# A change to a kernel

A Trainium2 kernel in raw Bass. Each change is traced through the code before it is run; then its result is given, and at the end why.

## The inputs

From the reference program:

~~~python
D_MODEL = 1024
BATCH = 1
SEQ = 256
DEPTH = 1
DEC_BATCH = 8
DEC_SEQ = 16
PAST_LEN = 128
CHUNK = 64
D_RNN = D_MODEL
N_LRU_BLOCKS = 16
LRU_BLOCK = D_RNN // N_LRU_BLOCKS
CONV_WIDTH = 4
LRU_C = 8.0
MLP_CHUNK = 128
N_MLP_GROUPS = 4
MLP_GROUP_DIM = D_MODEL // 8
D_MLP = N_MLP_GROUPS * MLP_GROUP_DIM
SPLITS = (D_RNN, 2 * D_RNN, 2 * D_RNN + D_MLP, 2 * D_RNN + 2 * D_MLP, 2 * D_RNN + 2 * D_MLP + D_MODEL)
N_IN = 2 * D_RNN + 2 * D_MLP + 2 * D_MODEL
N_EXPERTS = 32
TOP_K = 4
D_EXPERT = D_MODEL
SWIGLU_LIMIT = 7.0
SWIGLU_ALPHA = 1.702
MOE_BLOCK = 128
RMS_EPS = 1e-6
LN_EPS = 1e-5
kernel_name = "hawk_gmlp_moe_streaming_step"
_drawn_inputs = setup_inputs
def setup_inputs(seed: int = 0) -> dict:
    key = jax.random.key(seed)
    ks = iter(jax.random.split(key, 40))
    def nrm(shape, scale):
        return jax.random.normal(next(ks), shape, jnp.float32) * scale
    u_a = jax.random.uniform(next(ks), (DEPTH, D_RNN), jnp.float32, minval=0.9, maxval=0.999)
    return {
        "x_prompt": nrm((BATCH, SEQ, D_MODEL), 1.0),
        "x_sample": nrm((DEC_BATCH, DEC_SEQ, D_MODEL), 1.0),
        "state_conv": nrm((DEPTH, DEC_BATCH, CONV_WIDTH - 1, D_RNN), 1.0),
        "state_h": nrm((DEPTH, DEC_BATCH, D_RNN), 0.5),
        "norm1_g": 1.0 + nrm((DEPTH, D_MODEL), 0.02),
        "w_in": nrm((DEPTH, D_MODEL, N_IN), D_MODEL ** -0.5),
        "conv_w": nrm((DEPTH, CONV_WIDTH, D_RNN), CONV_WIDTH ** -0.5),
        "conv_b": nrm((DEPTH, D_RNN), 0.01),
        "w_rg": nrm((DEPTH, N_LRU_BLOCKS, LRU_BLOCK, LRU_BLOCK), LRU_BLOCK ** -0.5),
        "b_rg": nrm((DEPTH, D_RNN), 0.01),
        "w_ig": nrm((DEPTH, N_LRU_BLOCKS, LRU_BLOCK, LRU_BLOCK), LRU_BLOCK ** -0.5),
        "b_ig": nrm((DEPTH, D_RNN), 0.01),
        "lru_lambda": jnp.log(u_a) - jnp.log1p(-u_a),
        "ln_v_g": 1.0 + nrm((DEPTH, D_MLP), 0.02),
        "ln_v_b": nrm((DEPTH, D_MLP), 0.01),
        "w_s": nrm((DEPTH, N_MLP_GROUPS, MLP_CHUNK, MLP_CHUNK), MLP_CHUNK ** -0.5),
        "b_s": 1.0 + nrm((DEPTH, N_MLP_GROUPS, MLP_CHUNK), 0.1),
        "w_proj_a": nrm((DEPTH, D_RNN, D_MODEL), D_RNN ** -0.5),
        "w_proj_b": nrm((DEPTH, D_MLP, D_MODEL), D_MLP ** -0.5),
        "w_out": nrm((DEPTH, D_MODEL, D_MODEL), D_MODEL ** -0.5),
        "norm2_g": 1.0 + nrm((DEPTH, D_MODEL), 0.02),
        "w_router": nrm((DEPTH, D_MODEL, N_EXPERTS), D_MODEL ** -0.5),
        "b_router": nrm((DEPTH, N_EXPERTS), 0.01),
        "w_gate_up": nrm((DEPTH, N_EXPERTS, D_MODEL, 2 * D_EXPERT), D_MODEL ** -0.5),
        "b_gate_up": nrm((DEPTH, N_EXPERTS, 2 * D_EXPERT), 0.01),
        "w_down": nrm((DEPTH, N_EXPERTS, D_EXPERT, D_MODEL), D_EXPERT ** -0.5),
        "b_down": nrm((DEPTH, N_EXPERTS, D_MODEL), 0.01),
        "final_norm_g": 1.0 + nrm((D_MODEL,), 0.02),
    }
def setup_inputs(seed=0):
    import zlib
    import numpy as np
    out = dict(_drawn_inputs(seed))
    spreads = {}
    factors = {'b_rg': 23.801,
     'b_ig': 15.854,
     'ln_v_g': 2.831,
     'ln_v_b': 4.607,
     'b_gate_up': 8.0,
     'b_down': 8.0,
     'final_norm_g': 9.685}
    for name, (base, spread) in spreads.items():
        noise = np.random.default_rng([zlib.crc32(name.encode()), seed]).standard_normal(out[name].shape)
        drawn = base * np.exp(spread * noise) if base else spread * noise
        out[name] = __import__('jax').numpy.asarray(drawn.astype(out[name].dtype))
    for name, factor in factors.items():
        out[name] = (out[name] * factor).astype(out[name].dtype)
    return out
~~~

## The kernel

This version passes the check below. Parts that the changes do not touch are left out, as marked.

~~~python
from contextlib import ExitStack
import concourse.bass as bass
from concourse import mybir
ALU = mybir.AluOpType
ACT = mybir.ActivationFunctionType
F32 = mybir.dt.float32
F32R = mybir.dt.float32r
BF16 = mybir.dt.bfloat16
I32 = mybir.dt.int32
U32 = mybir.dt.uint32
AX_X = mybir.AxisListType.X
P = 128
D = 1024
CB = D // P
# ... lines 15 to 23 left out
NE = 32
TOPK = 4
LIMIT, ALPHA = 7.0, 1.702
RMS_EPS, LN_EPS = 1e-6, 1e-5
KB = 4
UC = 512
# ... lines 30 to 36 stand in the diff
Z_U = 2
PB_U = Z_U + 2 * NZ
# ... lines 39 to 45 stand in the diff
UNITS = ([((0, 1), PAIR)] + [(r, PAIR) for r in PAIR_RANKS[0:3]] + [((WIDE_RANK, NARROW_RANK), WIDE), (SOLO_RANKS[0:1], SOLO)]
         + [(r, PAIR) for r in PAIR_RANKS[3:7]] + [(SOLO_RANKS[1:2], SOLO)] + [(r, PAIR) for r in PAIR_RANKS[7:13]])
NU = len(UNITS)
LAST = NU - 1
LOADS = [EXP_U * sum(len(r) for r, _ in UNITS[:i_]) for i_ in range(NU + 1)]
OVER_STEP = 2 * SLOTS
OVER_SLOTS = tuple((LOADS[LAST] + m_) % RINGS for m_ in range(EXP_U))
OVER_ROWS = 5
OVER_GROUP = 8
OVER_GROUPS = -(-(T * TOPK // (SLOTS + 1)) // OVER_GROUP)
OVER_N = OVER_GROUP * OVER_GROUPS + 1
COMBINE_BANKS = (4, 6, 4)
def strips(shape):
    w = NE if shape is WIDE else SLOTS
    owner = [x for width, x in shape for _ in range(width // w)]
    return [(w * i, w, x) for i, x in enumerate(owner)]
# ... lines 62 to 67 left out
def hawk_gmlp_moe_streaming_step(
    nc, x_prompt, x_sample, state_conv, state_h, norm1_g, w_in, conv_w, conv_b, w_rg, b_rg, w_ig, b_ig,
    lru_lambda, ln_v_g, ln_v_b, w_s, b_s, w_proj_a, w_proj_b, w_out, norm2_g, w_router, b_router,
    w_gate_up, b_gate_up, w_down, b_down, final_norm_g,
    y_prompt, y_sample, new_conv_prompt, new_h_prompt, new_conv_sample, new_h_sample, new_v_sample,
):
    base = (nc.sbuf_base + 31) // 32 * 32
    with ExitStack() as ctx:
        def at(name, offset, shape, dt=F32):
            return nc.alloc_sbuf_tensor_at(name, shape, dt, offset=base + offset)
        def sem(name):
            return ctx.enter_context(nc.semaphore(name))
# ... lines 80 to 86 stand in the diff
        lru_a = at("lru_a", 81920, [P, CB // 2, T])
        wst = at("wst", 88064, [P, 2, MG, P])
        lng = at("lng", 92160, [P, DM])
        lnb = at("lnb", 79872, [P, DM])
        bsb = at("bsb", 71680, [P, MG, P])
        tmp = at("tmp", 94208, [P, CB // 2, T])
        state_out = at("state_out", 102400, [36, D])
        act_h = at("act_h", 102400, [P, CB, T], F32R)
        act_l = at("act_l", 114688, [P, CB, T], F32R)
        xt = at("xt", 102400, [P, CB, P])
        g1 = at("g1", 106496, [P, 2, UC])
        u1 = at("u1", 110592, [P, 2, UC])
        out_h = at("out_h", 106496, [P, D], F32R)
        out_l = at("out_l", 110592, [P, D], F32R)
# ... lines 101 to 106 left out
        xs = at("xs", 151552, [P, TT, D])
        bias_hl = at("bias_hl", 114688, [2 * NE, 2 * D], F32R)
        bdn = at("bdn", 184320, [3 * NE, D])
        bdn_hl = at("bdn_hl", 122880, [3 * NE, D], F32R)
        gate_b = at("gate_b", 163840, [P, CB, T])
        ws_raw = at("ws_raw", 163840, [P, 2, MG, P])
        state_in = at("state_in", 172032, [32, D])
# ... lines 114 to 126 left out
        ranked = at("ranked", 110592, [1, NE, NE])
# ... lines 128 to 130 left out
        bias_raw = at("bias_raw", 176128, [2 * NE, 2 * D])
# ... lines 132 to 134 left out
        y = at("y", 189440, [P, TT, D])
        lruw = at("lruw", 201728, [P, 2, CB, P])
        fnb = at("fnb", 205824, [P, D])
# ... lines 138 to 142 left out
        small = at("small", 211488, [P, 320])
# ... lines 144 to 147 left out
        h0 = small[:, 0:64].rearrange("p (c b) -> p c b", b=ST)
        st8 = small[:, 64:128]
# ... lines 150 to 174 left out
        over_v = at("over_v", 188416, [1, 3 * NE])
        xn2 = at("xn2", 126976, [P, TT, D])
        squares = at("squares", 201728, [P, D])
        squares3 = at("squares3", 126976, [P, 2, UC])
        lam8 = small[:, 128:152]
        bn = small[:, 152:170].rearrange("p (t k) -> p t k", k=6)
# ... lines 181 to 193 stand in the diff
        squared, rstd_in, rstd_out, xs_ready = sem("squared"), sem("rstd_in"), sem("rstd_out"), sem("xs_ready")
        rows_turned, rows_copied, xs_turned, xn_high, xn_ready = (
            sem("rows_turned"), sem("rows_copied"), sem("xs_turned"), sem("xn_high"), sem("xn_ready"))
        lam_in, lam_exp, lam_ln_in, lam_ln, lam_ready = (
            sem("lam_in"), sem("lam_exp"), sem("lam_ln_in"), sem("lam_ln"), sem("lam_ready"))
        z_ready, z_evac, conv_done = sem("z_ready"), sem("z_evac"), sem("conv_done")
        gates_mm, gates_read, decay_ready, mult_in, mult_ready, lru_ready, scanned = (
            sem("gates_mm"), sem("gates_read"), sem("decay_ready"), sem("mult_in"), sem("mult_ready"),
            sem("lru_ready"), sem("scanned"))
        vmix_read = sem("vmix_read")
        v_mm, v_read, ln_in, ln_out, v_ready = sem("v_mm"), sem("v_read"), sem("ln_in"), sem("ln_out"), sem("v_ready")
        ws_turned, ws_ready, vmix_mm, yb_ready = sem("ws_turned"), sem("ws_ready"), sem("vmix_mm"), sem("yb_ready")
        pb_mm, pb_read, pa_mm, mrg_ready, wo_mm, y_ready = (
            sem("pb_mm"), sem("pb_read"), sem("pa_mm"), sem("mrg_ready"), sem("wo_mm"), sem("y_ready"))
        st_packed, st_turned, st_ready = sem("st_packed"), sem("st_turned"), sem("st_ready")
        sq2, r2_in, r2_out, xn2_ready, y_turned, yt_ready, wr_loaded, wr_ready = (
            sem("sq2"), sem("r2_in"), sem("r2_out"), sem("xn2_ready"), sem("y_turned"), sem("yt_ready"),
            sem("wr_loaded"), sem("wr_ready"))
        logits_mm, top_ready, top_exp, mask_ready, pos_mm, post_mm, gat3_ready, gtab_ready = (
            sem("logits_mm"), sem("top_ready"), sem("top_exp"), sem("mask_ready"), sem("pos_mm"),
            sem("post_mm"), sem("gat3_ready"), sem("gtab_ready"))
        quarters_mm, quarters_ready = sem("quarters_mm"), sem("quarters_ready")
        gat_ready = sem("gat_ready")
        pick_ready, pick_used, sel_ready, sel_used = (
            sem("pick_ready"), sem("pick_used"), sem("sel_ready"), sem("sel_used"))
        order_ready, table_ready, column_ready, column_seen = (
            sem("order_ready"), sem("table_ready"), sem("column_ready"), sem("column_seen"))
        gathered, xt_ready, tg_ready, pick_tg_ready, out_ready, combined, y_added, gcol_ready = (
            sem("gathered"), sem("xt_ready"), sem("tg_ready"), sem("pick_tg_ready"), sem("out_ready"), sem("combined"),
            sem("y_added"), sem("gcol_ready"))
        wexp_used, gu_mm, clipped, up_clipped, silu_done, act_ready, act_turned, act_t_high, act_t_low = (
            sem("wexp_used"), sem("gu_mm"), sem("clipped"), sem("up_clipped"), sem("silu_done"), sem("act_ready"),
            sem("act_turned"), sem("act_t_high"), sem("act_t_low"))
        out_high, gate_ready = sem("out_high"), sem("gate_ready")
        r3_mean = sem("r3_mean")
        last_mm, last_high, last_low, last_combined, last_added = (
            sem("last_mm"), sem("last_high"), sem("last_low"), sem("last_combined"), sem("last_added"))
        sq3, r3_in, r3_out, out_final, stored = (
            sem("sq3"), sem("r3_in"), sem("r3_out"), [sem(f"out_final{t}") for t in range(TT)], sem("stored"))
# ... lines 233 to 240 stand in the diff
                return win[n % 2][:, :, c * UC:(c + 1) * UC]
            if n < PA_U:
                c = n - PB_U
                return wpb[0][:, :, c * UC:(c + 1) * UC]
# ... lines 245 to 253 stand in the diff
            if i < parts - 1:
                eng.wait_ge(ready, (parts - 1) * k + i + 1)
            else:
                eng.wait_ge(unit_used, unit + 1)
        samp_pad = xpad[:, :, PADP:].rearrange("p c (b j) -> p c b j", j=PADS)
        block = ctx.enter_context(nc.Block())
        @block.sync
        def _(sp):
# ... lines 262 to 264 left out
            for r, a in ((G1_R, norm1_g), (CBIAS_R, conv_b), (BRG_R, b_rg), (BIG_R, b_ig), (LAM_R, lru_lambda), (N2_R, norm2_g)):
# ... lines 266 to 269 left out
            def load_expert(n):
                sp.dma_start(exp_slot(n), exp_unit(n % 2, n // 2)).then_inc(exp_landed[n], 16)
            for n in range(MIX_U):
                if n >= MIX_RING:
                    sp.wait_ge(low_done, n - MIX_RING + 1)
                sp.dma_start(raw[:, n % MIX_RING], mix_unit(n)).then_inc(mix_landed[n % MIX_RING], 16)
# ... lines 276 to 318 stand in the diff
            for it in range(1, LAST):
                load_pass(LOADS[it], 0, ranked(it), lambda n: RINGS)
            sp.wait_ge(table_ready, 1)
            groups_on = sp.value_load(cnt_i[0:1, 0:1], min_val=0, max_val=OVER_GROUPS)
            with sp.Fori(0, OVER_GROUPS) as a:
                with sp.If(a < groups_on):
                    for b in range(OVER_GROUP):
# ... lines 326 to 332 stand in the diff
                sp.dma_start(dst, y[:, t, :]).then_inc(stored, 16)
            sp.wait_ge(stored, 8 * 16)
        @block.gpsimd
        def _(pool):
            step = [0]
            def link(ins):
# ... lines 339 to 352 left out
            for k, w in enumerate((w_rg, w_ig)):
# ... lines 354 to 373 left out
            link(pool.affine_select(out=onehot[:], in_=onehot[:], compare_op=ALU.not_equal, fill=1.0, base=-NE,
                                    pattern=[[-1, NE]], channel_multiplier=1))
            link(pool.affine_select(out=onehot[:], in_=onehot[:], compare_op=ALU.not_equal, fill=1.0, base=-2 * NE,
                                    pattern=[[-1, NE]], channel_multiplier=1))
            pool.affine_select(out=onehot[:], in_=onehot[:], compare_op=ALU.not_equal, fill=1.0, base=-3 * NE,
                               pattern=[[-1, NE]], channel_multiplier=1).then_inc(const_ready, 1)
# ... lines 380 to 385 stand in the diff
            pool.wait_ge(mrg_ready, CB)
            pool.dma_start(wr[:], w_router.rearrange("o (c p) e -> p (o c) e", p=P)).then_inc(wr_loaded, 16)
            for k in range(3):
                pool.dma_start(bdn[k * NE:(k + 1) * NE, :], b_down.rearrange("o e n -> (o e) n")).then_inc(late_loaded, 16)
            pool.wait_ge(const_ready, 5)
            link(pool.iota(iota_p[:], pattern=[[1, P]], base=int(FAR), channel_multiplier=0, allow_small_or_imprecise_dtypes=True))
# ... lines 392 to 403 left out
            def one_column(it, table, a):
                pool.wait_ge(pick_used, it)
                pool.tensor_copy(pos_e[:, :, 0:1], table[:, :, bass.ds(a, 1)]).then_inc(column_ready, 1)
            def two_columns(it, a, b):
                pool.wait_ge(pick_used, it)
                pool.tensor_copy(pos_e[:, :, 0:1], pos_q[:, :, bass.ds(a, 1)])
                pool.tensor_copy(pos_e[:, :, 1:2], pos_q[:, :, bass.ds(b, 1)]).then_inc(column_ready, 1)
            def gates_and_bias(it, a, b, split):
                pool.tensor_copy(gcol[:, :, 0:1, :], gtab[:, :, bass.ds(a, 1), :])
                pool.tensor_copy(gcol[:, :, 1:2, :], gtab[:, :, bass.ds(b, 1), :]).then_inc(gcol_ready, 1)
                pool.wait_ge(sel_used, it)
                pool.tensor_copy(sel[:, 0:split], onehot[0:2 * NE, bass.ds(a, 1)].broadcast_to([2 * NE, split]))
                pool.tensor_copy(sel[:, split:P], onehot[0:2 * NE, bass.ds(b, 1)].broadcast_to([2 * NE, P - split])).then_inc(sel_ready, 1)
            def prepare(it, unit):
                ranks, shape = UNITS[unit]
                ids = [pool.value_load(order_i[0:1, r:r + 1], min_val=0, max_val=NE - 1) for r in ranks]
                if len(ids) == 2:
                    two_columns(it, ids[0], ids[1])
                else:
                    one_column(it, pos_q, ids[0])
                picks(it, shape)
                gates_and_bias(it, ids[0], ids[-1], min(shape[0][0], 96))
# ... lines 426 to 429 left out
            for it in range(1, LAST):
                prepare(it, it)
            pool.wait_ge(table_ready, 1)
            groups_on = pool.value_load(cnt_i[0:1, 0:1], min_val=0, max_val=OVER_GROUPS)
            with pool.Fori(0, OVER_GROUPS) as a:
                with pool.If(a < groups_on):
                    for b in range(OVER_GROUP):
                        r, it = a * OVER_GROUP + b, a * OVER_GROUP + (LAST + b)
                        q = pool.value_load(over_q[0:1, bass.ds(r, 1)], min_val=0, max_val=3 * NE)
                        e = pool.value_load(over_e[0:1, bass.ds(r, 1)], min_val=0, max_val=NE - 1)
# ... lines 440 to 443 left out
            prepare(groups_on * OVER_GROUP + LAST, LAST)
        @block.scalar
        def _(act):
            def high(n):
                act.wait_ge(mix_landed[n % MIX_RING], 16 * (n // MIX_RING + 1))
                if n >= MIX_SPLIT:
                    act.wait_ge(unit_used, n - MIX_SPLIT + 1)
                act.activation(split_h[:, n % MIX_SPLIT], raw[:, n % MIX_RING], ACT.Copy).then_inc(high_done, 1)
# ... lines 452 to 459 left out
            for c in range(CB):
                act.wait_ge(xs_turned, c + 1)
                act.activation(act_h[:, c, :], ps[:, c, 0:T], ACT.Identity, scale=cols[:, G1_R + c:G1_R + c + 1]).then_inc(xn_high, 1)
# ... lines 463 to 468 left out
            def evacuate(c):
                for b in range(4):
                    wait_part(act, z_ready, 4, c, b, Z_U + 2 * c + 1)
                    src = ps[:, 4 * (c % 3 % 2) + b, 0:T]
                    if c < 2:
# ... lines 474 to 476 left out
                        continue
# ... lines 478 to 480 left out
            def sigmoids(hf):
                for k, (dst, r) in enumerate(((lru_r, BRG_R), (lru_i, BIG_R))):
# ... lines 483 to 490 left out
            def decays(hf):
                act.wait_ge(lam_ready, 1)
                act.wait_ge(gates_read, 2 * hf + 1)
                for b in range(4):
                    act.activation(lru_a[:, b], lru_r[:, b], ACT.Exp, scale=st8[:, 48 + 4 * hf + b:49 + 4 * hf + b])
                for b in range(4):
                    i_ = act.activation(lru_r[:, b], lru_r[:, b], ACT.Tanh, scale=st8[:, 56 + 4 * hf + b:57 + 4 * hf + b])
# ... lines 498 to 517 left out
            for n in range(PB_U + 3, MIX_U):
                high(n)
            act.preload_act_table(ACT.Sqrt)
            def square(k, t):
                n = TT * k + t
                act.wait_ge(y_ready, n + 1)
                if n >= 2:
                    act.wait_ge(sq2, n - 1)
                act.activation(squares[:, UC * (n % 2):UC * (n % 2) + UC], y[:, t, UC * k:UC * k + UC], ACT.Square,
                               accum_out=rt[:, 48 + n:49 + n]).then_inc(sq2, 1)
            def evacuate_turned(k, t):
                act.wait_ge(y_turned, TT * k + t + 1)
# ... lines 530 to 536 stand in the diff
                evacuate_turned(0, t)
            square(1, 0)
            evacuate_turned(1, 0)
            square(1, 1)
            act.wait_ge(r2_in, 1)
            act.activation(rt[:, 8:10], rt[:, 4:6], ACT.Sqrt).then_inc(r2_out, 1)
            evacuate_turned(1, 1)
            act.wait_ge(quarters_mm, 1)
            act.activation(logits_q[:], ps[:, 3, 0:T], ACT.Copy).then_inc(quarters_ready, 1)
            act.wait_ge(unit_used, MIX_U)
# ... lines 547 to 550 left out
            act.activation(rt[:, 10:11], rt[:, 6:7], ACT.Sqrt).then_inc(r2_out, 1)
# ... lines 552 to 555 left out
            act.wait_ge(top_ready, TT)
            for t in range(TT):
                i_ = act.activation(ex[:, t], lg[:, t], ACT.Exp, bias=rt[:, 16 + t:17 + t])
            i_.then_inc(top_exp, 1)
            act.preload_act_table(ACT.Silu)
            def evacuate_tokens(it, halves_):
# ... lines 562 to 568 stand in the diff
                    act.wait_ge(clipped, it * 2 + (j + 1))
                    act.activation(g1[:, j], g1[:, j], ACT.Silu, scale=ALPHA).then_inc(silu_done, 1)
                if last:
                    act.preload_act_table(ACT.Sqrt)
                else:
                    evacuate_tokens(it + 1, (0,))
                act.wait_ge(act_turned, it * 2 + 1)
                act.activation(act_t[:, 0:4, :].rearrange("p c s -> p (c s)"), ps[:, 0, :], ACT.Copy).then_inc(act_t_high, 1)
                if not last:
                    evacuate_tokens(it + 1, (1,))
                act.wait_ge(gate_ready, it + 1)
                if last:
                    for c in range(2):
                        act.wait_ge(last_mm, c + 1)
                        act.activation(out_h[:, UC * c:UC * c + UC], ps[:, 6 + c, :], ACT.Copy, scale=gate_now[:, 0:1]).then_inc(last_high, 1)
                    return
# ... lines 585 to 590 stand in the diff
            act.wait_ge(table_ready, 1)
            groups_on = act.value_load(cnt_i[0:1, 0:1], min_val=0, max_val=OVER_GROUPS)
            with act.Fori(0, OVER_GROUPS) as a:
                with act.If(a < groups_on):
                    for b in range(OVER_GROUP):
                        experts_pass(a * OVER_GROUP + (LAST + b), a * (OVER_GROUP * EXP_U) + (LOADS[LAST] + b * EXP_U), 1, False)
                act.nop()
            experts_pass(groups_on * OVER_GROUP + LAST, groups_on * (OVER_GROUP * EXP_U) + LOADS[LAST], len(UNITS[LAST][0]), True)
            for n in range(2 * TT):
# ... lines 600 to 603 left out
                act.activation(squares3[:, n % 2], y[:, t, UC * c:UC * c + UC], ACT.Square, accum_out=rt[:, 32 + n:33 + n]).then_inc(sq3, 1)
            for ts in (slice(0, 2), slice(2, 3)):
                act.wait_ge(r3_in, 1 if ts.start == 0 else 2)
                act.activation(rt[:, 40 + ts.start:40 + ts.stop], rt[:, 44 + ts.start:44 + ts.stop], ACT.Sqrt).then_inc(r3_out, 1)
        @block.vector
        def _(dve):
# ... lines 610 to 614 left out
            def low(n):
                dve.wait_ge(high_done, n + 1)
                dve.tensor_tensor(split_l[:, n % MIX_SPLIT], raw[:, n % MIX_RING],
                                  split_h[:, n % MIX_SPLIT].bitcast(F32), ALU.subtract).then_inc(low_done, 1)
            dve.wait_ge(squared, TT)
            link(dve.tensor_scalar(st8[:, 4:4 + TT], st8[:, 0:TT], 1.0 / D, RMS_EPS, ALU.mult, ALU.add))
# ... lines 621 to 626 left out
            dve.tensor_copy(n2c, ps[:, 0, N2_R:ROWS])
# ... lines 628 to 672 left out
            def lru(hf):
                cs = slice(4 * hf, 4 * hf + 4)
# ... lines 675 to 694 left out
            def lru_split(hf):
                cs = slice(4 * hf, 4 * hf + 4)
                dve.wait_ge(unit_used, PB_U)
# ... lines 698 to 760 left out
            for k in range(2):
                for b in range(4):
                    c = 4 * k + b
                    wait_part(dve, pa_mm, 4, k, b, PA_U + 2 * k + 1)
# ... lines 765 to 775 left out
            def add_mix(k, t):
                wait_part(dve, wo_mm, TT, k, t, WO_U + 2 * k + 1)
                dve.tensor_tensor(y[:, t, UC * k:UC * k + UC], y[:, t, UC * k:UC * k + UC], ps[:, 4 * (1 - k) + t, :],
                                  ALU.add).then_inc(y_ready, 1)
            def mean_square(ts, squared_parts, done):
                n, m = ts.start, ts.stop
                dve.wait_ge(sq2, squared_parts)
                link(dve.tensor_tensor(rt[:, n:m], rt[:, 48 + n:48 + m], rt[:, 48 + TT + n:48 + TT + m], ALU.add))
                link(dve.tensor_scalar(rt[:, 4 + n:4 + m], rt[:, n:m], 1.0 / D, RMS_EPS, ALU.mult, ALU.add))
                dve.reciprocal(rt[:, 4 + n:4 + m], rt[:, 4 + n:4 + m]).then_inc(r2_in, 1)
            def top_four(t):
                dve.wait_ge(r2_out, 1 if t < 2 else 2)
                dve.wait_ge(logits_mm, t + 1)
                link(dve.scalar_tensor_tensor(out=lg[:, t], in0=ps[:, LOGIT_BANKS[t], 0:NE], scalar=rt[:, 8 + t:9 + t], in1=brb[:],
# ... lines 790 to 794 left out
                dve.tensor_scalar(rt[:, 16 + t:17 + t], mx[:, t, 0:1], -1.0, None, ALU.mult).then_inc(top_ready, 1)
# ... lines 796 to 803 left out
            dve.tensor_tensor(wr[:], wr[:], n2c.unsqueeze(2).broadcast_to([P, CB, NE]), ALU.mult).then_inc(wr_ready, 1)
# ... lines 805 to 809 left out
            mean_square(slice(0, 2), TT + 2, 1)
# ... lines 811 to 817 left out
            mean_square(slice(2, 3), 2 * TT, 2)
# ... lines 819 to 834 left out
            link(dve.tensor_reduce(rt[:, 20:20 + TT], ex[:], AX_X, ALU.add))
            link(dve.reciprocal(rt[:, 24:24 + TT], rt[:, 20:20 + TT]))
            link(dve.tensor_tensor(gat[:], ex[:], rt[:, 24:24 + TT].unsqueeze(2).broadcast_to([P, TT, NE]), ALU.mult))
# ... lines 838 to 847 left out
            def split_of(unit):
                return 96 if UNITS[unit][1] is WIDE else SLOTS
# ... lines 850 to 861 left out
            link(dve.tensor_tensor(ranked[:], rank[0:1].unsqueeze(1).broadcast_to([1, NE, NE]),
                                   iota_s[0:1, 0:NE].unsqueeze(2).broadcast_to([1, NE, NE]), ALU.is_equal))
            link(dve.tensor_tensor(ranked[:], ranked[:], iota_s[0:1, 0:NE].unsqueeze(1).broadcast_to([1, NE, NE]), ALU.mult))
            link(dve.tensor_reduce(order_f[:], ranked[:], AX_X, ALU.add))
            dve.tensor_copy(order_i[:], order_f[:]).then_inc(order_ready, 1)
            def over_counts():
# ... lines 868 to 882 left out
                link(dve.scalar_tensor_tensor(out=groups[:], in0=iota_s[0:1, 0:OVER_GROUPS], scalar=float(OVER_GROUP),
# ... lines 884 to 888 left out
            def over_tables(row):
                    flat_found = found[:].rearrange("p j e -> p (j e)")
                    for dst, idx in ((over_q, iota_s[0:1, 1:3 * NE + 1].unsqueeze(1).broadcast_to([1, OVER_ROWS, 3 * NE])),
# ... lines 892 to 894 left out
                        flat = over_eq[:] if dst is over_q else over_eq[:].rearrange("p n (j e) -> p (n j) e", e=NE)
# ... lines 896 to 898 left out
                        if dst is over_q or row + OVER_ROWS < OVER_N:
# ... lines 900 to 906 left out
            def experts_pass(it, used, loads, split, table_row=None):
                for t in range(TT):
                    add_to_tokens(it, t)
                if table_row is not None:
                    over_tables(table_row)
                for j in range(2):
# ... lines 913 to 919 stand in the diff
                    dve.wait_ge(silu_done, it * 2 + (j + 1))
                    dve.scalar_tensor_tensor(out=u1[:, j], in0=u1[:, j], scalar=1.0, in1=g1[:, j],
                                             op0=ALU.add, op1=ALU.mult).then_inc(act_ready, 1)
                dve.wait_ge(act_turned, it * 2 + 2)
                dve.tensor_copy(act_t[:, 4:8, :].rearrange("p c s -> p (c s)"), ps[:, 1, :]).then_inc(act_t_low, 1)
# ... lines 925 to 927 left out
                if not split:
                    dve.wait_ge(gate_ready, it + 1)
                    for c in range(2):
                        dve.wait_ge(last_high, c + 1)
                        dve.scalar_tensor_tensor(out=out_l[:, UC * c:UC * c + UC], in0=ps[:, 6 + c, :], scalar=gate_now[:, 0:1],
                                                 in1=out_h[:, UC * c:UC * c + UC].bitcast(F32), op0=ALU.mult, op1=ALU.subtract).then_inc(last_low, 1)
# ... lines 934 to 939 left out
            for it in range(LAST):
                table_row = OVER_ROWS * (it - 1) if 0 < it <= OVER_N // OVER_ROWS else None
                experts_pass(it, LOADS[it], len(UNITS[it][0]), split_of(it + 1), table_row)
                if it == 0:
                    over_counts()
            groups_on = dve.value_load(cnt_i[0:1, 0:1], min_val=0, max_val=OVER_GROUPS)
            with dve.Fori(0, OVER_GROUPS) as a:
                with dve.If(a < groups_on):
                    for b in range(OVER_GROUP):
                        experts_pass(a * OVER_GROUP + (LAST + b), a * (OVER_GROUP * EXP_U) + (LOADS[LAST] + b * EXP_U), 1, SLOTS)
                dve.nop()
            last = groups_on * OVER_GROUP + LAST
            experts_pass(last, groups_on * (OVER_GROUP * EXP_U) + LOADS[LAST], len(UNITS[LAST][0]), None)
            dve.wait_ge(y_added, last * TT + TT)
            for n in range(2 * TT):
                c, t = n // TT, n % TT
                dve.wait_ge(last_combined, n + 1)
                dve.tensor_tensor(y[:, t, UC * c:UC * c + UC], y[:, t, UC * c:UC * c + UC], ps[:, 2 * t + c, :], ALU.add).then_inc(last_added, 1)
            for ts in (slice(0, 2), slice(2, 3)):
                n, m = ts.start, ts.stop
                dve.wait_ge(sq3, TT + m)
                link(dve.tensor_tensor(rt[:, 44 + n:44 + m], rt[:, 32 + n:32 + m], rt[:, 32 + TT + n:32 + TT + m], ALU.add))
                link(dve.tensor_scalar(rt[:, 44 + n:44 + m], rt[:, 44 + n:44 + m], 1.0 / D, RMS_EPS, ALU.mult, ALU.add))
                dve.reciprocal(rt[:, 44 + n:44 + m], rt[:, 44 + n:44 + m]).then_inc(r3_in, 1)
            dve.wait_ge(fnb_loaded, 16)
            for t, roots in ((0, 1), (1, 1), (2, 2)):
                dve.wait_ge(r3_out, roots)
                dve.scalar_tensor_tensor(out=y[:, t, :], in0=y[:, t, :], scalar=rt[:, 40 + t:41 + t], in1=fnb[:],
                                         op0=ALU.mult, op1=ALU.mult).then_inc(out_final[t], 1)
        @block.tensor
        def _(pe):
# ... lines 971 to 995 left out
            def channel_unit(slot, k_blocks, bank, act_hl, start, stop, ready=None, before=None):
                x_h, x_l = act_hl
                for b in range(4):
                    if before:
                        before(b)
                    for j in range(KB):
                        cols_ = slice(b * P, (b + 1) * P)
                        i_ = three(ps[:, bank + b, 0:T], split_h[:, slot, j, cols_], split_l[:, slot, j, cols_],
                                   x_h[:, k_blocks + j, :], x_l[:, k_blocks + j, :], start and j == 0, stop and j == KB - 1)
                    if b == 3:
                        i_.then_inc(unit_used, 1)
                    elif ready:
                        i_.then_inc(ready, 1)
            for h in range(2):
                pe.wait_ge(xn_ready, 4 * (h + 1))
                pe.wait_ge(low_done, h + 1)
                for t in range(TT):
                    for j in range(KB):
                        ts_ = slice(t * P, (t + 1) * P)
                        i_ = three(ps[:, t, :], act_h[:, KB * h + j, ts_], act_l[:, KB * h + j, ts_],
                                   split_h[:, h, j, :], split_l[:, h, j, :], h == 0 and j == 0, h == 1 and j == KB - 1)
                    if t == TT - 1:
                        i_.then_inc(unit_used, 1)
                    elif h:
                        i_.then_inc(v_mm, 1)
            def z_chunk(c, c_in_group, low_needed, bank_wait):
                for h in range(2):
                    pe.wait_ge(low_done, low_needed + (h + 1))
# ... lines 1024 to 1058 left out
            for k in range(2):
                pe.wait_ge(low_done, PB_U + k + 1)
                pe.wait_ge(z_evac, 4 * (9 + k))
                channel_unit((PB_U + k) % MIX_SPLIT, 0, 4 * (1 - k), (yb_h, yb_l), True, True, pb_mm)
            for k in range(2):
                for h in range(2):
                    n = PA_U + 2 * k + h
                    pe.wait_ge(lru_ready, h + 1)
                    pe.wait_ge(low_done, n + 1)
                    channel_unit(n % MIX_SPLIT, KB * h, 4 * (1 - k), (act_h, act_l), h == 0, h == 1, pa_mm if h else None,
                                 (lambda b: pe.wait_ge(pb_read, 4 * k + b + 1)) if h == 0 else None)
            def mix_tokens(k, h, t, js=range(KB)):
                n = WO_U + 2 * k + h
                pe.wait_ge(low_done, n + 1)
                pe.wait_ge(mrg_ready, 4 * (h + 1))
                for j in js:
                    ts_ = slice(t * P, (t + 1) * P)
# ... lines 1076 to 1078 left out
                if js[-1] == KB - 1:
                    if t == TT - 1:
                        i_.then_inc(unit_used, 1)
                    elif h:
                        i_.then_inc(wo_mm, 1)
            def turn_tokens(k, t):
# ... lines 1085 to 1087 left out
                for c in range(4):
                    i_ = pe.transpose(ps[:, 4 + t, c * P:(c + 1) * P], y[:, t, UC * k + c * P:UC * k + (c + 1) * P], ident[:])
# ... lines 1090 to 1140 left out
            pe.wait_ge(xn2_ready, TT)
            def gather(it):
                pe.wait_ge(pick_ready, it + 1)
                for c in range(CB):
                    for t in range(TT):
                        i_ = pe.matmul(ps[:, 4 + c // 4, c % 4 * P:(c % 4 + 1) * P], xn2[:, t, c * P:(c + 1) * P],
# ... lines 1147 to 1155 left out
            def combine(it, t):
                for k in range(2):
                    o = ps[:, COMBINE_BANKS[t] + k, :]
                    pe.matmul(o, pick_tg[:, t * P:(t + 1) * P], out_h[:, UC * k:UC * k + UC], start=True, stop=False)
                    i_ = pe.matmul(o, pick_tg[:, t * P:(t + 1) * P], out_l[:, UC * k:UC * k + UC], start=False, stop=True)
                i_.then_inc(combined, 1)
            def down_bias(t):
                for k in range(2):
                    i_ = pe.matmul(ps[:, COMBINE_BANKS[t] + k, :], gat_t[:, t * P:(t + 1) * P], bdn_hl[:, UC * k:UC * k + UC], start=True, stop=True)
# ... lines 1165 to 1173 left out
                    if t == 2:
                        pe.wait_ge(y_added, it * TT + 1)
                    if first:
                        down_bias(t)
                    else:
                        combine(it - 1, t)
# ... lines 1180 to 1186 stand in the diff
                def landed(n):
                    slot, turn_ = (unit + n) % RINGS, (unit + n) // RINGS + 1
                    pe.wait_ge(exp_landed[slot], later * 16 + 16 * turn_ if later is not None and slot in OVER_SLOTS else 16 * turn_)
                pe.wait_ge(tg_ready, it + 1)
                pe.wait_ge(sel_ready, it + 1)
                for b in range(4):
                    i_ = pe.matmul(ps[:, b, :], sel[:], bias_hl[:, UC * b:UC * b + UC], start=True, stop=False)
# ... lines 1194 to 1208 stand in the diff
                        add_up(it, first, (2,))
                if not last:
                    pe.wait_ge(y_added, it * TT + TT)
                    gather(it + 1)
                turn(it, 0)
                turn(it, 1)
                if not last:
# ... lines 1216 to 1236 stand in the diff
            pe.wait_ge(gat3_ready, 1)
            for t in range(TT):
                i_ = pe.transpose(ps[0:3 * NE, 6, t * P:(t + 1) * P], gat3[:, t].rearrange("p k e -> p (k e)"), ident[:])
            i_.then_inc(post_mm, 1)
            for it in range(LAST):
                experts_pass(it, LOADS[it], None, len(UNITS[it][0]), UNITS[it][1], it == 0, False)
            pe.wait_ge(table_ready, 1)
            groups_on = pe.value_load(cnt_i[0:1, 0:1], min_val=0, max_val=OVER_GROUPS)
            with pe.Fori(0, OVER_GROUPS) as a:
                with pe.If(a < groups_on):
                    for b in range(OVER_GROUP):
                        experts_pass(a * OVER_GROUP + (LAST + b), LOADS[LAST], a * OVER_GROUP + b, 1, SOLO, False, False)
                pe.nop()
            done = groups_on * OVER_GROUP + (LAST + 1)
            experts_pass(groups_on * OVER_GROUP + LAST, LOADS[LAST], groups_on * OVER_GROUP, len(UNITS[LAST][0]), UNITS[LAST][1], False, True)
            pe.wait_ge(pick_tg_ready, done)
            pe.wait_ge(y_added, done * TT)
            for c in range(2):
                pe.wait_ge(last_low, c + 1)
                for t in range(TT):
                    o = ps[:, 2 * t + c, :]
                    pe.matmul(o, pick_tg[:, t * P:(t + 1) * P], out_h[:, UC * c:UC * c + UC], start=True, stop=False)
                    pe.matmul(o, pick_tg[:, t * P:(t + 1) * P], out_l[:, UC * c:UC * c + UC], start=False, stop=True).then_inc(last_combined, 1)
_INS = ['x_prompt', 'x_sample', 'state_conv', 'state_h', 'norm1_g', 'w_in', 'conv_w', 'conv_b', 'w_rg', 'b_rg',
        'w_ig', 'b_ig', 'lru_lambda', 'ln_v_g', 'ln_v_b', 'w_s', 'b_s', 'w_proj_a', 'w_proj_b', 'w_out', 'norm2_g',
        'w_router', 'b_router', 'w_gate_up', 'b_gate_up', 'w_down', 'b_down', 'final_norm_g']
_OUTS = [((1, SEQ, D), 'float32'), ((ST, SF, D), 'float32'), ((1, 1, CW - 1, D), 'float32'), ((1, 1, D), 'float32'),
         ((1, ST, CW - 1, D), 'float32'), ((1, ST, D), 'float32'), ((1, ST, SF, DM), 'float32')]
def kernel(**inputs):
# ... lines 1266 to 1275 left out
    for i, (shape, dtype) in enumerate(_OUTS):
# ... lines 1277 to 1281 left out
~~~

## The check

Each version is built for the chip and then run in the instruction-level simulator with its race detector on. The run must end, and the outputs must be finite and agree with the reference within bounds. A version can fail by a data race, a semaphore race, a deadlock, NaN or inf, wrong values, a read of memory that it has not written, or a refusal by the build. The simulator fills memory that was never written with NaN and refuses most reads of bytes that still belong to an earlier tile.

## Change 1, to the kernel above

~~~diff
--- before.py
+++ after.py
@@ -30,7 +30,7 @@
 MIX_RING = 2
 MIX_SPLIT = 3
 SLOTS = 64
-RING_AT = (65536, 73728, 81920, 90112, 155648, 163840, 49152, 57344, 0, 24576, 8192, 32768, 16384, 40960, 139264, 147456)
+RING_AT = (65536, 81920, 155648, 49152, 0, 16384, 32768, 139264)
 RINGS = len(RING_AT)
 IN_CHUNKS = [5, 0, 1, 2, 3, 4, 6, 7, 8, 9]
 NZ = len(IN_CHUNKS) - 1
@@ -39,7 +39,8 @@
 PA_U = PB_U + 2
 WO_U = PA_U + 4
 MIX_U = WO_U + 4
-EXP_U = 12
+GU_U, DN_U = 4, 2
+EXP_U = GU_U + DN_U
 WIDE_RANK, NARROW_RANK, SOLO_RANKS = 2, NE - 1, (3, 4)
 PAIR_RANKS = [(r, r + 1) for r in range(5, NE - 1, 2)]
 PAIR, SOLO, WIDE = ((64, 0), (64, 1)), ((128, 0),), ((96, 0), (32, 1))
@@ -80,7 +81,7 @@
         split_h = at("split_h", 0, [P, MIX_SPLIT, KB, UC], F32R)
         split_l = at("split_l", 24576, [P, MIX_SPLIT, KB, UC], F32R)
         raw = at("raw", 49152, [P, MIX_RING, KB, UC])
-        wexp = [at(f"wexp{i}", offset, [P, 2 * D]) for i, offset in enumerate(RING_AT)]
+        wexp = [at(f"wexp{i}", offset, [P, 4 * D]) for i, offset in enumerate(RING_AT)]
         x_in = at("x_in", 126976, [P, TT, D])
         lru_r = at("lru_r", 65536, [P, CB // 2, T])
         lru_i = at("lru_i", 73728, [P, CB // 2, T])
@@ -181,13 +182,15 @@
         bnm = small[:, 170:176].rearrange("p (t k) -> p t k", k=2)
         rt = small[:, 192:256]
         n2c = small[:, 256:264]
+        n2p = small[:, 264:272]
         ps = ctx.enter_context(nc.psum_tensor("ps", [P, 8, 512], F32))
         x_loaded, rows_loaded = [sem(f"x_loaded{t}") for t in range(TT)], sem("rows_loaded")
         lruw_loaded, ws_loaded, ln_loaded = sem("lruw_loaded"), sem("ws_loaded"), sem("ln_loaded")
         late_loaded, y_loaded, bias_loaded = sem("late_loaded"), sem("y_loaded"), sem("bias_loaded")
-        fnb_loaded = sem("fnb_loaded")
+        fnb_loaded, n2p_loaded = sem("fnb_loaded"), sem("n2p_loaded")
         mix_landed = [sem(f"mix_landed{i}") for i in range(MIX_RING)]
         exp_landed = [sem(f"exp_landed{i}") for i in range(RINGS)]
+        last_landed = [sem(f"last_landed{x}") for x in range(2)]
         high_done, low_done, unit_used = sem("high_done"), sem("low_done"), sem("unit_used")
         const_ready, pool_step, dve_step = sem("const_ready"), sem("pool_step"), sem("dve_step")
         zeroed = sem("zeroed")
@@ -233,8 +236,8 @@
         def halves(w):
             return w.rearrange("o (h j p) n -> (o h) p j n", j=KB, p=P)
         win, wpa, wpb, wout = halves(w_in), halves(w_proj_a), halves(w_proj_b), halves(w_out)
-        wgu = w_gate_up.rearrange("o e (k p) n -> (o e) k p n", p=P)
-        wdn = w_down.rearrange("o e (m p k) n -> (o e) m p (k n)", k=2, p=P)
+        wgu = w_gate_up.rearrange("o e (m p k) n -> (o e) m p (k n)", k=2, p=P)
+        wdn = w_down.rearrange("o e (m p k) n -> (o e) m p (k n)", k=4, p=P)
         def mix_unit(n):
             if n < PB_U:
                 c = IN_CHUNKS[n // 2]
@@ -245,9 +248,9 @@
             w, m = (wpa, n - PA_U) if n < WO_U else (wout, n - WO_U)
             return w[m % 2][:, :, m // 2 * UC:(m // 2 + 1) * UC]
         def exp_unit(e, m):
-            if m < CB:
+            if m < GU_U:
                 return wgu[bass.ds(e, 1), m].rearrange("o p n -> (o p) n")
-            return wdn[bass.ds(e, 1), m - CB].rearrange("o p n -> (o p) n")
+            return wdn[bass.ds(e, 1), m - GU_U].rearrange("o p n -> (o p) n")
         def exp_slot(unit):
             return wexp[unit % RINGS][:]
         def wait_part(eng, ready, parts, k, i, unit):
@@ -276,43 +279,39 @@
                 if n == PA_U:
                     sp.wait_ge(v_ready, 1)
                     sp.dma_start(new_v_sample.rearrange("o b s d -> (o b s) d"), v[:, 2, :]).then_inc(stored, 16)
-                if n in (PA_U + 1, PA_U + 3, PA_U + 5, PA_U + 7):
+                if n in (PA_U + 1, PA_U + 4):
                     sp.wait_ge(st_packed, 2)
-                    load_expert((n - PA_U - 1) // 2)
+                    load_expert((n - PA_U - 1) // 3)
             sp.wait_ge(yb_ready, 1)
             sp.wait_ge(stored, 16)
             for t in range(2):
                 sp.dma_start(y[:, t, :], x_prompt[:, t * P:(t + 1) * P, :].rearrange("o p d -> (o p) d")).then_inc(y_loaded, 16)
             sp.dma_start(y[:, 2, :], x_sample.rearrange("b s d -> (b s) d")).then_inc(y_loaded, 16)
             sp.wait_ge(mrg_ready, CB)
-            load_expert(4)
-            load_expert(5)
-            sp.wait_ge(low_done, MIX_U - 1)
-            load_expert(6)
+            load_expert(2)
             sp.wait_ge(low_done, MIX_U)
-            load_expert(7)
-            sp.wait_ge(unit_used, MIX_U - 2)
-            load_expert(8)
-            load_expert(9)
+            load_expert(3)
             sp.wait_ge(st_ready, 1)
             sp.dma_start(new_conv_prompt.rearrange("o b k d -> (o b k) d"), state_out[0:3, :]).then_inc(stored, 16)
             sp.dma_start(new_conv_sample.rearrange("o b k d -> (o b k) d"), state_out[3:27, :]).then_inc(stored, 16)
             sp.dma_start(new_h_prompt.rearrange("o b d -> (o b) d"), state_out[27:28, :]).then_inc(stored, 16)
             sp.dma_start(new_h_sample.rearrange("o b d -> (o b) d"), state_out[28:36, :]).then_inc(stored, 16)
             sp.wait_ge(unit_used, MIX_U - 1)
-            load_expert(10)
-            load_expert(11)
+            load_expert(4)
             sp.wait_ge(unit_used, MIX_U)
-            for n in range(12, RINGS):
+            for n in range(5, RINGS):
                 load_expert(n)
             for n in range(RINGS, 2 * EXP_U):
                 sp.wait_ge(wexp_used, n - RINGS + 1)
                 sp.dma_start(exp_slot(n), exp_unit(n % 2, n // 2)).then_inc(exp_landed[n % RINGS], 16)
             sp.wait_ge(order_ready, 1)
-            def load_pass(unit, later, ids, ring):
+            def load_pass(unit, later, ids, ring, last=False):
                 for n in range(EXP_U * len(ids)):
                     m, x = n // len(ids), n % len(ids)
                     sp.wait_ge(wexp_used, later + (unit + n - ring(n) + 1))
+                    if last and m == EXP_U - 1:
+                        sp.dma_start(exp_slot(unit + n)[:, 0:2 * D], exp_unit(ids[x], m)[:, 0:2 * D]).then_inc(exp_landed[(unit + n) % RINGS], 16)
+                        continue
                     sp.dma_start(exp_slot(unit + n), exp_unit(ids[x], m)).then_inc(exp_landed[(unit + n) % RINGS], 16)
             def ranked(it):
                 return [sp.value_load(order_i[0:1, r:r + 1], min_val=0, max_val=NE - 1) for r in UNITS[it][0]]
@@ -326,7 +325,10 @@
                         e = sp.value_load(over_e[0:1, bass.ds(a * OVER_GROUP + b, 1)], min_val=0, max_val=NE - 1)
                         load_pass(LOADS[LAST], a * (OVER_GROUP * EXP_U) + b * EXP_U, [e], lambda n: EXP_U)
                 sp.nop()
-            load_pass(LOADS[LAST], groups_on * (OVER_GROUP * EXP_U), ranked(LAST), lambda n: EXP_U if n < EXP_U else RINGS)
+            ids = ranked(LAST)
+            load_pass(LOADS[LAST], groups_on * (OVER_GROUP * EXP_U), ids, lambda n: EXP_U if n < EXP_U else RINGS, True)
+            for x in range(2):
+                sp.dma_start(exp_slot(LOADS[NU] - 2 + x)[:, 2 * D:4 * D], exp_unit(ids[x], EXP_U - 1)[:, 2 * D:4 * D]).then_inc(last_landed[x], 16)
             for t, dst in ((0, y_prompt[:, 0:P, :].rearrange("o p d -> (o p) d")), (1, y_prompt[:, P:2 * P, :].rearrange("o p d -> (o p) d")),
                            (2, y_sample.rearrange("b s d -> (b s) d"))):
                 sp.wait_ge(out_final[t], 1)
@@ -380,6 +382,7 @@
             pool.dma_start(brb[:], b_router.broadcast_to([P, NE])).then_inc(late_loaded, 16)
             pool.wait_ge(gates_mm, 4)
             pool.dma_start(fnb[:], final_norm_g.rearrange("(o d) -> o d", o=1).broadcast_to([P, D])).then_inc(fnb_loaded, 16)
+            pool.dma_start(n2p.rearrange("p (m k) -> p m k", k=2), norm2_g.rearrange("o (m p k) -> p (o m) k", k=2, p=P)).then_inc(n2p_loaded, 16)
             pool.wait_ge(unit_used, PA_U)
             for k in range(2):
                 pool.dma_start(bias_raw[k * NE:(k + 1) * NE, :], b_gate_up.rearrange("o e n -> (o e) n")).then_inc(bias_loaded, 16)
@@ -530,7 +533,8 @@
                 act.activation(yt[:, 4 * k:4 * k + 4, t * P:(t + 1) * P],
                                ps[:, 4 + t, :].rearrange("p (c t) -> p c t", t=P), ACT.Copy).then_inc(yt_ready, 1)
             def normalise(t):
-                act.activation(xn2[:, t, :], y[:, t, :], ACT.Copy, scale=rt[:, 8 + t:9 + t]).then_inc(xn2_ready, 1)
+                act.activation(xn2[:, t, :].rearrange("p (m k q) -> p m k q", k=2, q=P), y[:, t, :].rearrange("p (m q k) -> p m k q", k=2, q=P),
+                               ACT.Copy, scale=rt[:, 8 + t:9 + t]).then_inc(xn2_ready, 1)
             for t in range(TT):
                 square(0, t)
             for t in range(TT):
@@ -562,7 +566,7 @@
                 for k in halves_:
                     act.wait_ge(gathered, it * 2 + (k + 1))
                     for c in range(4):
-                        i_ = act.activation(xt[:, 4 * k + c, :], ps[:, 4 + k, c * P:(c + 1) * P], ACT.Copy, scale=n2c[:, 4 * k + c:4 * k + c + 1])
+                        i_ = act.activation(xt[:, 4 * k + c, :], ps[:, 4 + k, c * P:(c + 1) * P], ACT.Copy, scale=n2p[:, 4 * k + c:4 * k + c + 1])
                     i_.then_inc(xt_ready, 1)
             def experts_pass(it, used, loads, last):
                 for j in range(2):
@@ -585,6 +589,7 @@
                 act.wait_ge(wexp_used, used + EXP_U * loads)
                 act.activation(out_h[:], ps[:, 6:8, :].rearrange("p a b -> p (a b)"), ACT.Copy, scale=gate_now[:, 0:1]).then_inc(out_high, 1)
             act.wait_ge(stored, 5 * 16)
+            act.wait_ge(n2p_loaded, 16)
             evacuate_tokens(0, (0, 1))
             for it in range(LAST):
                 experts_pass(it, LOADS[it], len(UNITS[it][0]), False)
@@ -913,7 +918,7 @@
                     if j == 0:
                         dve.wait_ge(gu_mm, it + 1)
                     else:
-                        dve.wait_ge(wexp_used, used + CB * loads)
+                        dve.wait_ge(wexp_used, used + GU_U * loads)
                     dve.tensor_scalar(g1[:, j], ps[:, j, :], LIMIT, None, ALU.min).then_inc(clipped, 1)
                     dve.tensor_scalar(u1[:, j], ps[:, 2 + j, :], LIMIT, -LIMIT, ALU.min, ALU.max).then_inc(up_clipped, 1)
                     dve.wait_ge(up_clipped, it * 2 + (j + 1))
@@ -1180,7 +1185,7 @@
             def turn(it, j):
                 pe.wait_ge(act_ready, it * 2 + (j + 1))
                 for c in range(4):
-                    rows_ = u1[:, j, 2 * P * (c // 2):2 * P * (c // 2 + 1)].rearrange("p (q k) -> p k q", k=2)[:, c % 2, :]
+                    rows_ = u1[:, j].rearrange("p (q k) -> p k q", k=4)[:, c, :]
                     i_ = pe.transpose(ps[:, j, c * P:(c + 1) * P], rows_, ident[:])
                 i_.then_inc(act_turned, 1)
             def experts_pass(it, unit, later, experts, shape, first, last):
@@ -1194,15 +1199,18 @@
                 i_.then_inc(sel_used, 1)
                 pe.wait_ge(xt_ready, it * 2 + 2)
                 for k in range(CB):
-                    for x in range(experts):
-                        landed(experts * k + x)
+                    if k % 2 == 0:
+                        for x in range(experts):
+                            landed(experts * (k // 2) + x)
                     for b in (0, 2, 1, 3):
                         for s0, w, x in strips(shape):
+                            at_ = 2 * D * (k % 2) + UC * b
                             i_ = pe.matmul(ps[s0:s0 + w, b, :], xt[:, k, s0:s0 + w],
-                                           wexp[(unit + experts * k + x) % RINGS][:, UC * b:UC * b + UC], start=False, stop=k == CB - 1)
+                                           wexp[(unit + experts * (k // 2) + x) % RINGS][:, at_:at_ + UC], start=False, stop=k == CB - 1)
                         if k == CB - 1 and b == 2:
                             i_.then_inc(gu_mm, 1)
-                    i_.then_inc(wexp_used, experts)
+                    if k % 2 == 1:
+                        i_.then_inc(wexp_used, experts)
                     if k == 1:
                         add_up(it, first, (0, 1))
                     if k == 3:
@@ -1216,21 +1224,24 @@
                     token_gates(it + 1)
                 pe.wait_ge(act_t_high, it + 1)
                 pe.wait_ge(act_t_low, it + 1)
-                for m in range(CB // 2):
+                for m in range(DN_U):
                     for x in range(experts):
-                        landed(experts * (CB + m) + x)
-                    steps = [(kk, c) for kk in range(2) for c in range(2)]
-                    if last and m == CB // 2 - 1:
-                        steps = [(kk, c) for c in range(2) for kk in range(2)]
-                    for kk, c in steps:
-                        k = 2 * m + kk
+                        landed(experts * (GU_U + m) + x)
+                    steps = [(kk, c) for kk in range(4) for c in range(2)]
+                    if last and m == DN_U - 1:
+                        steps = steps[0:4] + [(kk, c) for c in range(2) for kk in range(2, 4)]
+                    for n, (kk, c) in enumerate(steps):
+                        k = 4 * m + kk
+                        if last and m == DN_U - 1 and n == 4:
+                            for x in range(experts):
+                                pe.wait_ge(last_landed[x], 16)
                         for s0, w, x in strips(shape):
                             i_ = pe.matmul(ps[s0:s0 + w, 6 + c, :], act_t[:, k, s0:s0 + w],
-                                           wexp[(unit + experts * (CB + m) + x) % RINGS][:, D * kk + UC * c:D * kk + UC * c + UC],
+                                           wexp[(unit + experts * (GU_U + m) + x) % RINGS][:, D * kk + UC * c:D * kk + UC * c + UC],
                                            start=k == 0, stop=k == CB - 1)
                         if last and k == CB - 1:
                             i_.then_inc(last_mm, 1)
-                    if not last or m < CB // 2 - 1:
+                    if not last or m < DN_U - 1:
                         i_.then_inc(wexp_used, experts)
             gather(0)
             token_gates(0)
~~~

### Trace

1. Hunks in order.
   - `RING_AT`: 16 slots become 8. `EXP_U` goes from 12 to 6 (`GU_U` 4, `DN_U` 2).
   - `wexp`: row of `4 * D` floats.
   - New `n2p` = `small[:, 264:272]`; new semaphores `n2p_loaded`, `last_landed[2]`.
   - `wgu`, `wdn`, `exp_unit`: new row grouping.
   - Sync queue: early loads moved and merged; `load_pass` gains `last`; two trailing half loads.
   - Pool queue: DMA into `n2p`.
   - Scalar: `normalise` permutes columns; `evacuate_tokens` scales by `n2p`; one new wait.
   - Vector: the second clip waits `used + GU_U * loads`.
   - Tensor: `turn` strides by 4; gate/up and down loops re-indexed.

2. Slot bytes. A row is 4 * 1024 * 4 = 16384 bytes. The slots are 65536–81920, 81920–98304, 155648–172032, 49152–65536, 0–16384, 16384–32768, 32768–49152 and 139264–155648. The old sixteen slots of 8192 cover exactly these bytes, so no new address enters the ring.

3. First fill against the mixing buffers. `PB_U` = 2 + 18 = 20, `PA_U` = 22, `WO_U` = 26, `MIX_U` = 30.
   - Unit 2 keeps the `mrg_ready` wait that old loads 4 and 5 had.
   - Unit 3 covers both halves of `raw` and follows `low_done >= 30`.
   - Unit 4 covers `split_h` slots 0 and 1. Mix units 27 and 28 were the last in them (27 % 3 = 0, 28 % 3 = 1), and `unit_used >= 29` covers both.
   - Units 5 to 7 follow `unit_used >= 30`, which frees slot 2 and all of `split_l`.

4. Do units 0 and 1 arrive too early? Unit 0 now issues at n = 23 over 65536–81920: `lru_r`, `bsb`, `lru_i`, `lnb`. The upper half, `lru_i` and `lnb`, used to be overwritten at n = 25. SP has by then passed `v_ready`, `st_packed >= 2` and, through the mix load of n = 23, `low_done >= 22`. `lnb` is the layer-norm bias, which by its name goes into `v`, and `v_ready` precedes. For `lru_i` the deciding lines (675 to 694 and 698 to 760) are left out. The lower half, `lru_r`, was already taken at the same point under the same `st_packed` wait, which suggests that the wait marks the end of the recurrence, without proving it for `lru_i`.

5. Unit 1 issues at n = 26 over 81920–98304 (`lru_a`, `wst`, `lng`, most of `tmp`), formerly at n = 27 and 29. It has `low_done >= 25`. `low(24)` follows `high(24)`, which waits `unit_used >= 22`, so both projection-B units are finished and with them the producers of `yb`, including the reads of `wst`. A late reader of `tmp` in the merge lines (765 to 775, left out) cannot be excluded here. This stays the residual doubt.

6. Ring counts. `LOADS[16]` = 6 * 30 = 180 and `LOADS[17]` = 192.
   - First trip: n = 8 waits `wexp_used >= 1`; the pair's first m adds 2.
   - Middle: a pass at `unit` waits `unit + n - 7`. Its slot's prior user, `unit + n - 8`, is counted at exactly that value. For a pair, m needs n = 2m + 1, hence `unit + 2m - 6`, while PE has already given `unit + 2m`. No cycle arises.
   - Overflow: `OVER_SLOTS` = 4, 5, 6, 7, 0, 1. Pass r waits 180 + 6r + n - 5. For r = 1 that is 181 + n, exactly the release of pass 0's unit n. For r = 0 it is 175 + n, above the needed 173 + n.
   - Last pass: n = 6 and 7 use slots 2 and 3, outside the overflow set, and wait 179 and 180 plus `later`. n = 8 returns to slot 4 and waits 181 plus `later`, which the first m satisfies with 182.

7. Landing counts. `landed` expects 16 * ((unit + n) // 8 + 1), plus `later * 16` in the overflow slots. Slot 4 at unit 180 has 22 earlier landings (4, 12, …, 172) and 180 // 8 + 1 = 23. Unit 188 expects 24. A slot's next DMA is issued only after PE released it, and PE first waited for the prior landing, so two DMAs on one semaphore are never open together.

8. Split final load. For m = 5, n = 10 and 11 load columns 0:2D of slots 190 % 8 = 6 and 7 and still give 16. The trailing DMAs write 2D:4D of the same slots. Are they ordered after the earlier readers, units 182 and 183? SP has passed the n = 11 wait, 184 plus `later`, so yes. PE runs steps (0,0), (0,1), (1,0), (1,1), which touch only the first 2D columns, then waits `last_landed[x] >= 16` at n == 4. Each `last_landed` gets one DMA. Then (2,0), (3,0), (2,1), (3,1) follow, so `last_mm` rises once for c = 0 and once for c = 1, as ACT expects.

9. Gate/up contraction. `wgu` puts row 256m + 2p + k on partition p, at offset k * 2D. PE uses slot m = k // 2 and `at_ = 2 * D * (k % 2) + UC * b`: the same row. `normalise` writes destination 256m + 128k + q from source 256m + 2q + k, so chunk c = 2m + k, lane q carries feature 256m + 2q + k. After the gather, `xt[:, c]` therefore has matching partitions. `n2p` column 2m + k, partition p, is `norm2_g[256m + 2p + k]`, the matching scale. Printed router code uses `yt` and `n2c`, not `xn2`, so it keeps natural order.

10. Down contraction. `wdn` puts row 512m + 4p + kk at offset `D * kk`. `turn` takes u1 half j, elements 4q + c, so `act_t[:, 4j + c]` carries 512j + 4q + c. With k = 4m + kk both agree. Bank flags: `start` at k = 0 and `stop` at k = 7, once per strip in each bank.

11. Release counts. Gate/up increments by `experts` on k = 1, 3, 5, 7, giving 4 * experts = `GU_U * loads`, so the Vector wait for j = 1 sees all four banks complete. Down adds 2 * experts, making `EXP_U * loads` for ACT's `out_h` copy. On the last pass the final increment is absent, but ACT returns before that wait. Matmuls complete in program order, as the Trainium skill's TensorE page states, so one increment on the last strip covers the earlier ones.

12. `n2p` bytes and order. Pool's DMA writes them and raises `n2p_loaded` by 16; ACT waits for 16 before `evacuate_tokens(0, …)`. Columns 264:272 lie inside the 320 of `small`. The slices in lines 150 to 174 are left out, so another user there cannot be ruled out; the printed slices end at 264.

13. Operand legality. `normalise` has a partition dim and three free dims, fp32, SBUF to SBUF. The strided transpose input stays within its partition. Each DMA run is 8 bytes for `n2p` and 16 KiB for weights. Descriptor counts are far below the 65,535 per engine that the Trainium skill's DMA page gives for the SP queue.

14. Weighing. Layout, ring arithmetic, split load and counts all agree. What remains is unseen: a late reader of `lru_i` or `tmp` under units 0 and 1 (a data race), or a second user of 264:272. The riskiest new access in print is the trailing half load into slots 6 and 7; it is closed by the n = 11 wait on `wexp_used` before it and by `pe.wait_ge(last_landed[x], 16)` after it. The forecast is a pass.

Verdict before the run: it passes the check (chance of passing: 77 in 100).

### Result

The version passed the check. It also gave the right result on a Trainium2 chip.

## Why change 1 passed

A near version failed with a semaphore race:

~~~text
SemaphoreRace: PE (I-12183) waits for semaphore $120 exp_landed6 >= 384, which can be met by SP (I-2155) (incremented it to 384) and also by SP (I-2165) (incremented it to 400): on hardware the wait may pass after either.
~~~

From that version to this one:

~~~diff
--- before.py
+++ after.py
@@ -191,4 +191,5 @@
         mix_landed = [sem(f"mix_landed{i}") for i in range(MIX_RING)]
         exp_landed = [sem(f"exp_landed{i}") for i in range(RINGS)]
+        last_landed = [sem(f"last_landed{x}") for x in range(2)]
         high_done, low_done, unit_used = sem("high_done"), sem("low_done"), sem("unit_used")
         const_ready, pool_step, dve_step = sem("const_ready"), sem("pool_step"), sem("dve_step")
@@ -310,4 +311,5 @@
                     sp.wait_ge(wexp_used, later + (unit + n - ring(n) + 1))
                     if last and m == EXP_U - 1:
+                        sp.dma_start(exp_slot(unit + n)[:, 0:2 * D], exp_unit(ids[x], m)[:, 0:2 * D]).then_inc(exp_landed[(unit + n) % RINGS], 16)
                         continue
                     sp.dma_start(exp_slot(unit + n), exp_unit(ids[x], m)).then_inc(exp_landed[(unit + n) % RINGS], 16)
@@ -326,8 +328,6 @@
             ids = ranked(LAST)
             load_pass(LOADS[LAST], groups_on * (OVER_GROUP * EXP_U), ids, lambda n: EXP_U if n < EXP_U else RINGS, True)
-            for h in range(2):
-                for x in range(2):
-                    n, cols_ = LOADS[NU] - 2 + x, slice(2 * D * h, 2 * D * (h + 1))
-                    sp.dma_start(exp_slot(n)[:, cols_], exp_unit(ids[x], EXP_U - 1)[:, cols_]).then_inc(exp_landed[n % RINGS], 16)
+            for x in range(2):
+                sp.dma_start(exp_slot(LOADS[NU] - 2 + x)[:, 2 * D:4 * D], exp_unit(ids[x], EXP_U - 1)[:, 2 * D:4 * D]).then_inc(last_landed[x], 16)
             for t, dst in ((0, y_prompt[:, 0:P, :].rearrange("o p d -> (o p) d")), (1, y_prompt[:, P:2 * P, :].rearrange("o p d -> (o p) d")),
                            (2, y_sample.rearrange("b s d -> (b s) d"))):
@@ -1190,7 +1190,7 @@
                 i_.then_inc(act_turned, 1)
             def experts_pass(it, unit, later, experts, shape, first, last):
-                def landed(n, part=0):
+                def landed(n):
                     slot, turn_ = (unit + n) % RINGS, (unit + n) // RINGS + 1
-                    pe.wait_ge(exp_landed[slot], later * 16 + (16 * turn_ + part) if later is not None and slot in OVER_SLOTS else 16 * turn_ + part)
+                    pe.wait_ge(exp_landed[slot], later * 16 + 16 * turn_ if later is not None and slot in OVER_SLOTS else 16 * turn_)
                 pe.wait_ge(tg_ready, it + 1)
                 pe.wait_ge(sel_ready, it + 1)
@@ -1235,5 +1235,5 @@
                         if last and m == DN_U - 1 and n == 4:
                             for x in range(experts):
-                                landed(experts * (GU_U + m) + x, 16)
+                                pe.wait_ge(last_landed[x], 16)
                         for s0, w, x in strips(shape):
                             i_ = pe.matmul(ps[s0:s0 + w, 6 + c, :], act_t[:, k, s0:s0 + w],
~~~

The weakest place is the last down unit, loaded by two DMAs per expert into one slot so that PE can start on the first half. In the near version both halves raised `exp_landed[n % RINGS]`. Unit 190 is the 24th landing of slot 6, so its first half brings the count to 24 * 16 = 384 and its second to 400. PE's `landed` waited for 384 with nothing ordering the second DMA's increment after that wait or after the increments that it counted; the message names this pair, SP I-2155 and I-2165, for `exp_landed6`.

The rule comes from the message (a wait that two increments can meet) and from the Trainium skill's DMA page: engines finish independently, so increments of two DMAs in flight can together fill a count before the first has fully landed. That page reports stale data from this on trn2.

Here `load_pass` sends columns `0:2 * D` on `exp_landed`, and the rest goes to `.then_inc(last_landed[x], 16)`. PE's `pe.wait_ge(last_landed[x], 16)` stands at `n == 4`, before `kk` 2 and 3 read the second half. Each `last_landed` has one DMA. Reuse of the slot is held by the `n` = 11 wait: 180 + 11 - 8 + 1 = 184 plus `later`.

The trace in hindsight. The forecast was right. Step 8 decided it: one DMA per `last_landed`, waited for before the second half is read. Step 7 supplied the matching rule, that two DMAs on one `exp_landed` are never open together; its counts 22, 23 and 24 recount correctly.

Step 13 is false in "Each DMA run is 8 bytes for `n2p` and 16 KiB for weights": the split loads have runs of 2 * 1024 * 4 = 8192 bytes. Nothing depended on it.

Step 4 judged `lnb` by its name and `lru_i` without its readers; step 5 left `tmp` open; step 12 left columns 264:272 open, all on left-out lines. The clean run settles these doubts for the checker, and the right chip result agrees without proving the order.

To carry over. When one load is split so that its consumer can start on the first part, check that the second DMA raises a semaphore of its own whenever its increment is ordered neither after the wait for the first part nor after the increments which that wait counts.
